# A change to a kernel

A Trainium2 kernel in raw Bass. Each change is traced through the code before it is run; then its result is given, and at the end why.

## The inputs

From the reference program:

~~~python
D_MODEL = 1024
BATCH = 1
SEQ = 512
DEPTH = 1
EPS = 1e-6
HG_HEADS = 8
HG_DK = 128
HG_DV = D_MODEL // HG_HEADS
HG_KW = HG_HEADS * HG_DK
HG_VW = HG_HEADS * HG_DV
HG_CHUNK = 32
CONV_WIDTH = D_MODEL
CONV_K = 31
IN_SIZES = (HG_KW, HG_KW, HG_VW, HG_VW, CONV_WIDTH, CONV_WIDTH, D_MODEL, D_MODEL)
IN_SPLITS = tuple(int(s) for s in np.cumsum(IN_SIZES)[:-1])
N_IN = sum(IN_SIZES)
PEER_HEADS = 8
PEER_NKEYS = 128
PEER_EXPERTS = PEER_NKEYS * PEER_NKEYS
PEER_DQ = 256
PEER_TOPK = 16
PEER_BLOCK = 128
DEPTH_2 = 2
N_MIXERS = 3
HEAD_DIM = 64
BLOCK = 128
D_FF = 4 * D_MODEL
A_HEADS = D_MODEL // HEAD_DIM
A_GROUPS = ((128, 1, 6), (512, 4, 5), (2048, 16, 5))
B_HEADS = D_MODEL // (2 * HEAD_DIM)
C_HEADS = D_MODEL // HEAD_DIM
C_KV_HEADS = 4
C_GROUP = C_HEADS // C_KV_HEADS
GRID_W = 64
ROPE_THETA = 10000.0
AXIS_ROPE_DIM = HEAD_DIM // 2
NUM_BUCKETS = 32
REL_MAX_DISTANCE = 1024
REL_BIAS_HEADS = A_HEADS
_drawn_inputs = setup_inputs
def setup_inputs(seed=0):
    out = dict(first_inputs(seed))
    for name, value in second_inputs(seed + 1).items():
        if name != "x":
            out[name + "_2"] = value
    return out
def setup_inputs(seed=0):
    import zlib
    import numpy as np
    out = dict(_drawn_inputs(seed))
    spreads = {}
    factors = {'ada_b': 2.876,
     'norm1_g': 6.731,
     'hg_norm_g': 8.0,
     'conv_b': 7.927,
     'conv_ln_g': 8.0,
     'conv_ln_b': 8.0,
     'norm2_g': 6.133,
     'norm_mix_g_2': 4.848,
     'norm_final_g_2': 8.237,
     'b_lambda_2': 4.903,
     'b_subln_g_2': 46.441,
     'norm_mlp_g_2': 3.424}
    for name, (base, spread) in spreads.items():
        noise = np.random.default_rng([zlib.crc32(name.encode()), seed]).standard_normal(out[name].shape)
        drawn = base * np.exp(spread * noise) if base else spread * noise
        out[name] = jnp.asarray(drawn.astype(out[name].dtype))
    for name, factor in factors.items():
        out[name] = (out[name] * factor).astype(out[name].dtype)
    return out
~~~

## The kernel

This version passes the check below. Parts that the changes do not touch are left out, as marked.

~~~python
import itertools
from contextlib import ExitStack, contextmanager
import numpy as np
import concourse.bass as bass
from concourse import mybir
from concourse.alu_op_type import AluOpType as ALU
P = 128
T = 512
D = 1024
KT = D // P
TT = T // P
EPS = 1e-6
HEADS = 8
CONV_K = 31
LEVELS = (64, 32, 16, 8, 4, 2, 1)
PEER_HEADS, NKEYS, TOPK = 8, 128, 16
SLOTS = PEER_HEADS * TOPK
# ... lines 18 to 23 stand in the diff
ORDER = (3, 0, 1, 2)
FIRST, HOT, BETWEEN = 24, 24, 12
U_BUFS, V_BUFS = 5, 4
LAMBDA_INIT = 0.8 - 0.6 * float(np.exp(-0.3))
NEG = -1.0e30
LOWEST = -3.0e38
STRIP = T + (TT - 1) * P
RING = 4
BANKS = 4
Q_ADA1, Q_HEADS, Q_GATES, Q_WA, Q_WB, Q_WOUT, Q_WQ, Q_PEER = 0, 2, 6, 10, 11, 12, 13, 15
Q_QKV_A, Q_WO_A, Q_MLP_A = 47, 50, 51
Q_QKV_B, Q_WO_B, Q_MLP_B, Q_END = 59, 62, 63, 71
# ... lines 36 to 45 left out
RS_HEAD, RS_LN, RS_B = 1, 9, 15
SPLIT_NORM = {0: 0, 1: 1, 3: 2, 4: 3, 5: 4, 6: 5}
# ... lines 48 to 53 stand in the diff
    def value(self):
        v = self.count
# ... lines 56 to 58 left out
    def mark(self, ins):
        ins.then_inc(self.sem, 1)
        self.count += 1
    def wait(self):
        self.eng.wait_ge(self.sem, self.value())
    def done(self, ins):
        self.mark(ins)
        self.wait()
# ... lines 67 to 72 left out
    def loop(self, n, per):
        at = self.count
        with self.eng.Fori(0, n) as i:
            self.regs.append((i, per))
            yield i
            self.regs.pop()
        assert self.count - at == per, (self.count - at, per)
        self.count = at + n * per
def build(nc, panels, xT, cols, consts, lmask, keysT, oh, rel, blam, ada_rest, u_rows, v_rows, outT, gdram, adram, btab, strips_dram):
# ... lines 82 to 84 left out
    AX = mybir.AxisListType
    v_, s_, g_, t_ = nc.vector, nc.scalar, nc.gpsimd, nc.tensor
    ctx = ExitStack()
    with ctx:
        def sb(name, shape, dt=F32):
# ... lines 90 to 95 left out
        def sem(name):
            return ctx.enter_context(nc.semaphore(name))
        ps = ctx.enter_context(nc.psum_tensor("ps", [P, 8, 512], F32))
# ... lines 99 to 103 left out
        uT, uT_r = both("uT", [P, KT, T])
        ring, ring_r = both("ring", [P, RING, KT, P])
        high_w = sb("high_w", [P, RING, KT, P], F32R)
        sq, sq_r = both("sq", [P, KT, T])
        st = sb("st", [P, 4, T])
        ms, sr, rt, rstd = (st[:, n, :] for n in range(4))
        with nc.sbuf_tensor("arena", [P, 27520], F32) as arena:
            pass
        parts = [sb(f"part{n}", [P, KT, T], F32R) for n in range(4)]
        between_r = sb("between", [P, 19968 - 4 * KT * T], F32R)
        part_x = sb("part_x", [P, KT, T], F32R)
        sb("rest", [P, 27520 - 19968 - KT * T])
# ... lines 116 to 120 left out
        ident, iota = cst[:, 0:P], cst[:, P:2 * P]
        def view(at, *shape):
            n = int(np.prod(shape))
            a = arena[:, at:at + n]
            if len(shape) == 1:
                return a
            names = "abcd"[:len(shape)]
            return a.rearrange("p (" + " ".join(names) + ") -> p " + " ".join(names),
                               **{names[k]: shape[k] for k in range(1, len(shape))})
        og, cv, sga, sgb = (view(4096 * n, KT, T) for n in range(4))
        og_r, cv_r, sga_r = parts[:3]
        at = 4096
# ... lines 133 to 196 left out
        qT, kT = (view(4096 * n, KT, T) for n in range(2))
        qT_r, kT_r = parts[:2]
        vtok = view(8192, TT, D)
        pb = view(12288, 2, 2, TT, T)
# ... lines 201 to 210 stand in the diff
        nm = sb("nm", [P, 4, TT])
        rz = sb("rz", [P, 2, TT])
        zt = sb("zt", [P, 4, TT])
# ... lines 214 to 219 left out
        w_slot = [sem(f"w_slot{i}") for i in range(RING)]
        hi_ready, lo_ready = sem("hi_ready"), sem("lo_ready")
        gemm_done = sem("gemm_done")
        bank_free = [sem(f"bank_free{i}") for i in range(BANKS)]
# ... lines 224 to 233 left out
        strips_out = sem("strips_out")
# ... lines 235 to 239 left out
        lvl_done, lvl_evac, v_free = sem("lvl_done"), sem("lvl_evac"), sem("v_free")
        o_copied, osq_ready, og_ready = sem("o_copied"), sem("osq_ready"), sem("og_ready")
# ... lines 242 to 248 left out
        hot_ready, gmm_done, g_evac = (sem(n) for n in ("hot_ready", "gmm_done", "g_evac"))
# ... lines 250 to 257 left out
        vt_done, vt_sb = sem("vt_done"), sem("vt_sb")
# ... lines 259 to 271 stand in the diff
        out_done, carried = sem("out_done"), sem("carried")
# ... lines 273 to 316 left out
        def _(pe):
# ... lines 318 to 594 left out
            def attention(s, r, q_qkv, q_wo):
# ... lines 596 to 600 left out
                def token_major(j):
                    pe.wait_ge(bank_free[j % BANKS], 2 * (q_qkv + 2) + j // BANKS + 1)
                    if 8 * s + j >= 2:
                        pe.wait_ge(vt_sb, 8 * s + j - 1)
                    for tt in range(TT):
                        last = t_.transpose(ps[:, 4 + j % 2, tt * P:(tt + 1) * P], vf[:, j % 2, tt * P:(tt + 1) * P], ident)
                    last.then_inc(vt_done, 1)
                for j in range(8):
                    panel(q_qkv + 2, j, (uT_r, sq_r))
                    if j:
                        token_major(j - 1)
                token_major(7)
# ... lines 613 to 627 stand in the diff
                    for hh in range(2):
                        own = slice(64 * hh, 64 * hh + 64)
                        t_.matmul(ps[:, (2 * qt + hh) % BANKS, :], qT[own, n, qt * P:(qt + 1) * P], kT[own, n, :],
                                  start=True, stop=True).then_inc(a["lg_done"], 1)
                def turn(par, src, u, qt):
                    pe.wait_ge(a["pn_ready"], u * 4 + (qt + 1))
                    pe.wait_ge(a["pt_ready"], u * 4 + (qt + 1))
                    for kt in range(TT):
                        last = t_.transpose(ps[:, 4 + qt % 2, kt * P:(kt + 1) * P],
                                            pb[:, par, src, qt, kt * P:(kt + 1) * P], ident)
                    last.then_inc(a["tr_done"], 1)
                def weighted(n, par, hh, u, kt):
# ... lines 640 to 659 stand in the diff
                    if u:
                        pe.wait_ge(b_out, u)
                    for qt in range(TT):
                        last = t_.matmul(ps[:, 7, qt:qt + 1], sq[:, 0, qt * P:(qt + 1) * P], ones[:, 0:1], start=True, stop=True)
                    last.then_inc(stat_done, 1)
                def spread_b(u):
                    pe.wait_ge(rs_sqrt, u + RS_B + 1)
                    for qt in range(TT):
                        last = t_.matmul(ps[:, 7, qt * P:(qt + 1) * P], norm_b[:, 2, qt:qt + 1].to_broadcast([P, P]), ident,
                                         start=True, stop=True)
                    last.then_inc(b_spread, 1)
                def round_b(n):
                    for p in range(TT):
# ... lines 673 to 679 left out
                        for qt in ((), (0,), (1, 2), (3,))[p]:
                            turn(n % 2, 0, n, qt)
                        if p == 2 and n >= 2:
                            spread_b(n - 2)
                    if n == B_HEADS - 1:
# ... lines 685 to 702 stand in the diff
                                             start=True, stop=True)
                    last.then_inc(alb_done, 1)
# ... lines 705 to 727 left out
        def _(act):
# ... lines 729 to 835 left out
            def head(h, hh, q8, ahead, before=True, last=False):
# ... lines 837 to 862 left out
                for n in range(7):
# ... lines 864 to 873 left out
                    s_.activation(db[:, n % 2, :], db[:, n % 2, :], ACT.Exp).then_inc(e_ready, 1)
# ... lines 875 to 880 left out
                if not (isinstance(h, int) and h == HEADS - 1):
# ... lines 882 to 890 stand in the diff
            value_copy(Q_HEADS, 2)
            head(0, 0, Q_HEADS, 2, before=False)
            make_strips(0)
            with act.Fori(0, HEADS // 2 - 2) as i:
# ... lines 895 to 1094 left out
                down(e + 1)
                last_before(5 if s == 1 else 7, e + 2)
# ... lines 1097 to 1104 stand in the diff
                    s_.activation(vtok[:, :, j * P:(j + 1) * P], ps[:, 4 + j % 2, :].rearrange("p (a b) -> p a b", a=TT),
                                  ACT.Copy).then_inc(vt_sb, 1)
                for j in range(24):
# ... lines 1108 to 1110 left out
                        root(RS_NORM[2 if s == 0 else 5], 3 if s == 0 else 6)
                    if j == 1 and s == 0:
# ... lines 1113 to 1119 stand in the diff
                        token_major(j - 17)
                token_major(7)
                def exp(n, par, hh, qt, e=None):
                    act.wait_ge(a["nm_ready"], n * 8 + ((4 * hh + qt if e is None else e) + 1))
                    s_.activation(pb[:, par, hh, qt, :], pb[:, par, hh, qt, :], ACT.Exp, bias=nm[:, 2 * par + hh, qt:qt + 1], scale=-1.0,
                                  accum_out=zt[:, 2 * par + hh, qt:qt + 1]).then_inc(a["p_ready"], 1)
                def turned(to, u, qt):
# ... lines 1127 to 1142 stand in the diff
                    act.wait_ge(a["o_ready"], u + 2)
                    act.wait_ge(stat_done, u + RS_B)
                    s_.activation(sq[:, 0, :], sq[:, 1 + u % 2, :], ACT.Square).then_inc(bsq_ready, 1)
                def high_b(u):
                    act.wait_ge(b_out, u + 1)
                    s_.activation(kT_r[:, u, :], act_out[:, 0, :], ACT.Copy).then_inc(b_high, 1)
                def round_b(n):
                    more = n + 1 < B_HEADS
                    for e in range(2 * TT):
                        if more:
                            exp(n + 1, (n + 1) % 2, e % 2, e // 2, e)
                            if e >= 6 and n + 3 < B_HEADS:
                                strips(2 * n + 6 + e % 2, e % 2)
                        if e == TT - 1 and n:
                            copied_b(n - 1)
                        if e >= TT - 1 and e < 2 * TT - 1:
# ... lines 1159 to 1194 stand in the diff
                else:
                    strips(2, 0)
                    strips(3, 1)
# ... lines 1198 to 1216 left out
        def _(ve):
# ... lines 1218 to 1222 left out
            def carry_waits():
                ve.sem_inc(carried, 1)
# ... lines 1225 to 1672 left out
            S.wait()
            down(0, q + GROUPS - 1, 3)
            norms_2_3()
            def attention(s, q_qkv):
                a = att[s]
                if s:
                    rsqrt(RS_NORM[5], D)
# ... lines 1680 to 1693 stand in the diff
                            S.mark(v_.scalar_tensor_tensor(out=hT[:, k, :], in0=hT[:, k, :], scalar=col("final", k), in1=sr[:],
# ... lines 1695 to 1728 stand in the diff
                    S.done(v_.reciprocal(rz[:, 1, :], z[1]))
                    S.mark(v_.scalar_tensor_tensor(out=zeps[:, n, :], in0=z[0], scalar=EPS, in1=z[0], op0=ALU.mult, op1=ALU.mult))
                    S.done(v_.scalar_tensor_tensor(out=rz[:, 0, :], in0=z[0], scalar=lamc[:, 3:4], in1=rz[:, 1, :],
                                                   op0=ALU.mult, op1=ALU.mult))
                def combine_b(n, qt):
                    v_.scalar_tensor_tensor(out=pb[:, n % 2, 0, qt, :], in0=pb[:, n % 2, 1, qt, :], scalar=rz[:, 0, qt:qt + 1],
                                            in1=pb[:, n % 2, 0, qt, :], op0=ALU.mult, op1=ALU.add).then_inc(a["pn_ready"], 1)
# ... lines 1736 to 1758 left out
                def round_b(n):
                    for e in range(2 * TT):
                        if n + 1 < B_HEADS:
                            if e < 2:
                                strip_wait(n + 1, e)
# ... lines 1764 to 1770 left out
                            root_b(n - 2)
# ... lines 1772 to 1790 stand in the diff
                    S.done(v_.tensor_tensor(gm[:, 1, :], wg[:, 0, :], wg[:, 1, :], ALU.add))
                    S.done(v_.tensor_tensor(gm[:, 1, :], gm[:, 1, :], wg[:, 2, :], ALU.add))
                    S.done(v_.reciprocal(gm[:, 2, :], gm[:, 1, :]))
# ... lines 1794 to 1808 stand in the diff
                    ve.wait_ge(o_high, KT)
                    v_.tensor_tensor(qT_r[:, 7, :], qT[:, 7, :], kT_r[:, 7, :], ALU.subtract).then_inc(a["oT_ready"], 1)
                else:
                    for e in range(2 * TT):
                        if e < 2:
                            strip_wait(0, e)
# ... lines 1815 to 1831 left out
            norm(7, lambda k: col("final2", k))
# ... lines 1833 to 1839 stand in the diff
            for s in (f_ready, lvl_evac, o_copied, att[1]["o_ready"]):
                po.sem_inc(s, 1)
            def low(i, j):
                po.wait_ge(hi_ready, i * RING + (j + 1))
                g_.tensor_tensor(ring_r[:, j], ring[:, j], high_w[:, j], ALU.subtract).then_inc(lo_ready, 1)
            def second_attention():
# ... lines 1846 to 1892 stand in the diff
            at_b = 8 * (Q_WO_B - Q_HEADS) // RING
            at_gates = 8 * (Q_GATES - Q_HEADS) // RING
            with po.Fori(0, at_gates) as i:
# ... lines 1896 to 1899 left out
            for k in range(KT):
                for j in range(RING):
                    if j == 2:
                        po.wait_ge(og_high, k + 1)
                        g_.tensor_tensor(og_r[:, k, :], og[:, k, :], sq_r[:, k, :], ALU.subtract).then_inc(og_low, 1)
# ... lines 1905 to 1929 left out
            for n in range(16 * GROUPS):
                low(at_peer + n // RING, n % RING)
                if n == 14:
                    po.wait_ge(expert_ready, 1)
# ... lines 1934 to 1938 left out
                        gather_v(k)
# ... lines 1940 to 1956 stand in the diff
            low(at_b, RING - 1)
            with po.Fori(0, N_SPLIT // RING - at_b - 1) as i:
                for j in range(RING):
# ... lines 1960 to 1997 left out
    s_, t_ = np.arange(P)[:, None], np.arange(P)[None, :]
# ... lines 1999 to 2009 left out
    h0 = 0
    for g, (win, dil, nh) in enumerate(A_GROUPS):
# ... lines 2012 to 2028 left out
        args.append(nc.dram_tensor(name, a.shape, mybir.dt.from_np(a.dtype), kind="ExternalInput").ap())
# ... lines 2030 to 2032 left out
    btab = nc.dram_tensor("btab", [2, A_HEADS, 1024], F32, kind="Internal").ap()
    strips_dram = nc.dram_tensor("strips_dram", [2 * A_HEADS, P, STRIP], F32, kind="Internal").ap()
# ... lines 2035 to 2039 left out
~~~

## The check

Each version is built for the chip and then run in the instruction-level simulator with its race detector on. The run must end, and the outputs must be finite and agree with the reference within bounds. A version can fail by a data race, a semaphore race, a deadlock, NaN or inf, wrong values, a read of memory that it has not written, or a refusal by the build. The simulator fills memory that was never written with NaN and refuses most reads of bytes that still belong to an earlier tile.

## Change 1, to the kernel above

~~~diff
--- before.py
+++ after.py
@@ -18,6 +18,9 @@
 A_HEADS = 16
 A_GROUPS = ((128, 1, 6), (512, 4, 5), (2048, 16, 5))
 B_HEADS = 8
+CLASSES = 4
+NEAR = A_GROUPS[0][2] // 2
+PAIRS_A = A_HEADS // 2
 GROUPS = 16
 DENSE = T - P
 DENSE_TILES = DENSE // P
@@ -48,6 +51,14 @@
 FOLDED = (3, 4, 5, 6)
 SUMMED = {1: 0, 2: 6, 4: 20, 5: 27, 6: 34, 7: 41}
 SQUARED = {0: 0, 1: 8, 2: 16, 4: 32, 5: 40, 6: 48, 7: 56}
+def keys_of(n, qt):
+    return range(max(0, qt - 1), min(TT, qt + 2)) if n < NEAR else range(qt, qt + 1)
+def by_class(x):
+    return x.rearrange("p (i r) -> p r i", r=CLASSES)
+def classes(x):
+    return x.rearrange("p (r i) -> p r i", r=CLASSES)
+def copies_a(n, e):
+    return 8 * n + e + 1 if n < NEAR else 8 * NEAR + 2 * (n - NEAR) + e % 2 + 1
 class Steps:
     def __init__(self, eng, sem):
         self.eng, self.sem, self.count, self.regs = eng, sem, 0, []
@@ -201,10 +212,7 @@
         strip = view(20480, 2, STRIP)
         strip_b = [strip, sq[:].rearrange("p a b -> p (a b)")[:, 3 * T:3 * T + 2 * STRIP].rearrange("p (a b) -> p a b", a=2)]
         pt = view(22272, 2, TT, T)
-        staged_0 = [between_r[:, T * n:T * n + T] for n in range(6)]
-        staged_in = [[uT_r[:, n, :] for n in range(6)], [uT_r[:, 6, :], uT_r[:, 7, :]] + [sq_r[:, n, :] for n in range(3, 7)]]
         vf = view(22272, 2, T)
-        vs = view(26368, 2, TT, P)
         zs = slot[:, :, 0:A_HEADS * TT].rearrange("p a (b c) -> p a b c", c=TT)
         wg = sb("wg", [P, 3, TT])
         gm = sb("gm", [P, 4, TT])
@@ -259,13 +267,14 @@
         v_copied, v_turned = sem("v_copied"), sem("v_turned")
         g_in = [sem(f"g_in{i}") for i in range(2)]
         hid_ready = [sem(f"hid_ready{i}") for i in range(3)]
-        strip_in = [[sem(f"strip_in{s}{i}") for i in range(2 + 2 * s)] for s in range(2)]
+        strip_in = [[sem(f"strip_in{s}{i}") for i in range(4)] for s in range(2)]
         att = []
         for s in range(2):
             att.append({n: sem(f"{n}_{s}") for n in (
-                "staged", "lg_done", "nm_ready", "p_ready", "pn_ready", "tr_done", "pt_ready", "av_done",
-                "o_ready", "oT_ready", "lse", "v_staged", "zeroed")})
+                "lg_done", "nm_ready", "p_ready", "pn_ready", "tr_done", "pt_ready", "av_done",
+                "o_ready", "oT_ready", "lse")})
         al_ready, alb_done, weighed = sem("al_ready"), sem("alb_done"), sem("weighed")
+        near_lse, near_rows = sem("near_lse"), sem("near_rows")
         o_high, b_spread = sem("o_high"), sem("b_spread")
         b_high, b_out = sem("b_high"), sem("b_out")
         bsq_ready = sem("bsq_ready")
@@ -613,15 +622,68 @@
                 pe.wait_ge(vt_sb, 8 * s + 8)
                 for b in range(BANKS):
                     pe.wait_ge(bank_free[b], 2 * (q_qkv + 3))
-                def logit(n, par, hh, qt):
-                    if qt == 0:
-                        pe.wait_ge(a["staged"], n * 10 + (5 * hh + 5))
-                    if not (isinstance(n, int) and n * 8 + 4 * hh + qt < 4):
-                        pe.wait_ge(a["nm_ready"], n * 8 + (4 * hh + qt - 3))
-                    to = staged_0 if isinstance(n, int) and n == 0 else staged_in[par]
-                    q2, k2, kl = to[hh], to[2 + hh], to[4 + hh]
-                    t_.matmul(ps[:, qt, :], q2[:, qt * P:(qt + 1) * P], k2, start=True, stop=False)
-                    t_.matmul(ps[:, qt, :], q2[:, qt * P:(qt + 1) * P], kl, start=False, stop=True).then_inc(a["lg_done"], 1)
+                def logit_out(n, qt, hh):
+                    if n < NEAR:
+                        return ps[:, (2 * qt + hh) % BANKS, 0:P * len(keys_of(n, qt))]
+                    return ps[:, 2 * ((n + 1) % 2) + hh, qt * P:(qt + 1) * P]
+                def logits_a(n, qt):
+                    free = 8 * n + 2 * qt - 2 if n < NEAR else 8 * NEAR - 2 if n == NEAR else 8 * (n - 1)
+                    if free > 0:
+                        pe.wait_ge(a["nm_ready"], free)
+                    keys = keys_of(n, qt)
+                    for hh in range(2):
+                        own = slice(64 * hh, 64 * hh + 64)
+                        t_.matmul(logit_out(n, qt, hh), qT[own, n, qt * P:(qt + 1) * P], kT[own, n, keys[0] * P:(keys[-1] + 1) * P],
+                                  start=True, stop=True).then_inc(a["lg_done"], 1)
+                def turn_a(n, e):
+                    qt, hh = e // 2, e % 2
+                    pe.wait_ge(a["pn_ready"], 8 * n + e + 1)
+                    if n < NEAR:
+                        if 8 * n + e >= 2:
+                            pe.wait_ge(a["pt_ready"], 8 * n + e - 1)
+                    elif qt == 0:
+                        pe.wait_ge(a["pt_ready"], copies_a(n - 1, 6 + hh))
+                    for i in range(len(keys_of(n, qt))):
+                        to = i if n < NEAR else qt
+                        last = t_.transpose(ps[:, 4 + hh, to * P:(to + 1) * P], pb[:, n % 2, hh, qt, i * P:(i + 1) * P], ident)
+                    if n < NEAR or qt == TT - 1:
+                        last.then_inc(a["tr_done"], 1)
+                def weighted_a(n, hh):
+                    pe.wait_ge(a["pt_ready"], copies_a(n, 6 + hh))
+                    if n:
+                        pe.wait_ge(a["o_ready"], 2 * n + hh - 1)
+                    for qt in range(TT):
+                        keys = keys_of(n, qt)
+                        for kt in keys:
+                            last = t_.matmul(ps[:, 6 + hh, qt * P:(qt + 1) * P], vtok[:, kt, n * P:(n + 1) * P],
+                                             pt[:, hh, kt if n < NEAR else 0, qt * P:(qt + 1) * P],
+                                             start=(kt == keys[0]), stop=(kt == keys[-1]))
+                    last.then_inc(a["av_done"], 1)
+                def round_a(m):
+                    near = m + 1 < NEAR
+                    if m + 1 <= NEAR:
+                        for qt in range(2 if near else TT):
+                            logits_a(m + 1, qt)
+                    if m:
+                        weighted_a(m - 1, 0)
+                    if near:
+                        logits_a(m + 1, 2)
+                    if m:
+                        weighted_a(m - 1, 1)
+                    if near:
+                        logits_a(m + 1, 3)
+                    elif m + 2 < PAIRS_A:
+                        for qt in range(TT):
+                            logits_a(m + 2, qt)
+                    if m == PAIRS_A - 2:
+                        pe.wait_ge(near_lse, 7)
+                        pe.wait_ge(a["nm_ready"], 8 * m + 8)
+                        for qt in range(TT):
+                            last = t_.matmul(ps[:, 2, qt * P:(qt + 1) * P], gm[:, 2, qt:qt + 1].to_broadcast([P, P]), ident,
+                                             start=True, stop=True)
+                        last.then_inc(near_rows, 1)
+                    for e in range(8):
+                        turn_a(m, e)
                 def two_logits(n, qt):
                     if n or qt >= 2:
                         pe.wait_ge(a["nm_ready"], 8 * n + 2 * qt - 2)
@@ -640,20 +702,10 @@
                     if kt == 0:
                         pe.wait_ge(a["pt_ready"], u * 4 + 6)
                         pe.wait_ge(a["o_ready"], u * 1 + 1)
-                        if s == 0:
-                            pe.wait_ge(a["v_staged"], n * 1 + 1)
-                    ins = t_.matmul(ps[:, 6 + (hh if s == 0 else 0), :], vtok[:, kt, n * P:(n + 1) * P] if s else vs[:, par, kt, :],
-                                    pt[:, hh if s == 0 else par, kt, :],
+                    ins = t_.matmul(ps[:, 6, :], vtok[:, kt, n * P:(n + 1) * P], pt[:, par, kt, :],
                                     start=(kt == 0), stop=(kt == TT - 1))
                     if kt == TT - 1:
                         ins.then_inc(a["av_done"], 1)
-                def quarters(i, c, more=True, before=True):
-                    for qt in range(TT):
-                        if more:
-                            logit(i * 2 + (c + 1) // 2, (c + 1) // 2 % 2, (c + 1) % 2, qt)
-                        if before:
-                            weighted(i * 2 + (c - 1) // 2, (c - 1) // 2 % 2, (c - 1) % 2, i * 4 + (c - 1), qt)
-                        turn(c // 2 % 2, c % 2, i * 4 + c, qt)
                 def bstat(u):
                     pe.wait_ge(rs_ms, u + RS_B)
                     pe.wait_ge(bsq_ready, u + 1)
@@ -685,18 +737,13 @@
                         bstat(n - 1)
                 if s == 0:
                     for qt in range(TT):
-                        logit(0, 0, 0, qt)
-                    quarters(0, 0, before=False)
-                    with pe.Fori(0, 3) as i:
-                        for c in range(1, 5):
-                            quarters(i, c)
-                    quarters(3, 1)
-                    quarters(3, 2)
-                    quarters(3, 3, more=False)
-                    for kt in range(TT):
-                        weighted(7, 1, 1, 15, kt)
+                        logits_a(0, qt)
+                    for m in range(PAIRS_A):
+                        round_a(m)
+                    for hh in range(2):
+                        weighted_a(PAIRS_A - 1, hh)
                     pe.wait_ge(al_ready, 1)
-                    pe.wait_ge(a["o_ready"], 18)
+                    pe.wait_ge(a["o_ready"], A_HEADS)
                     for g in range(3):
                         for qt in range(TT):
                             last = t_.matmul(ps[:, 5 + g, qt * P:(qt + 1) * P], wg[:, g, qt:qt + 1].to_broadcast([P, P]), ident,
@@ -882,9 +929,12 @@
                     ada_load(h, 4)
                     ada_load(h, 5)
             def make_strips(c):
-                act.dma_start(strips_dram[8 * c:8 * c + 8],
-                              bass.AP(tensor=btab.tensor, offset=8 * 1024 * c + P - 1, ap=[[1024, 8], [-1, P], [1, STRIP]]))\
-                   .then_inc(strips_out, 16)
+                for first, last in ((0, 2 * NEAR), (2 * NEAR, 8)) if c == 0 else ((8 * c, 8 * c + 8),):
+                    near = first < 2 * NEAR or first >= A_HEADS
+                    step, zero = (1, P - 1) if near else (CLASSES, T - 1)
+                    act.dma_start(strips_dram[first:last],
+                                  bass.AP(tensor=btab.tensor, offset=1024 * first + zero, ap=[[1024, last - first], [-step, P], [1, STRIP]]))\
+                       .then_inc(strips_out, 16)
             act.wait_ge(tab_dram, 16)
             ada_load(0, 0)
             ada_load(0, 1)
@@ -1097,8 +1147,8 @@
             def attention(s, r, q_qkv):
                 a = att[s]
                 def strips(u, hh):
-                    to, landed = (strip, strip_in[0][hh]) if s == 0 else (strip_b[u // 2 % 2], strip_in[1][u % 4])
-                    at = slice(u + s * A_HEADS, u + s * A_HEADS + 1) if isinstance(u, int) else bass.ds(u, 1)
+                    to, landed = strip_b[u // 2 % 2], strip_in[s][u % 4]
+                    at = slice(u + s * A_HEADS, u + s * A_HEADS + 1)
                     act.dma_start(to[:, hh:hh + 1, :], strips_dram[at].rearrange("u p y -> p u y")).then_inc(landed, 16)
                 def token_major(j):
                     act.wait_ge(vt_done, 8 * s + j + 1)
@@ -1113,7 +1163,7 @@
                         root(RS_NORM[3], 4)
                     if j == 2:
                         if s == 0:
-                            act.wait_ge(strips_out, 64)
+                            act.wait_ge(strips_out, 80)
                         strips(0, 0)
                         strips(1, 1)
                     if j > 16:
@@ -1127,16 +1177,56 @@
                     act.wait_ge(a["tr_done"], u * 4 + (qt + 1))
                     s_.activation(pt[:, to, :, qt * P:(qt + 1) * P],
                                   ps[:, 4 + qt % 2, :].rearrange("p (a b) -> p a b", a=TT), ACT.Copy).then_inc(a["pt_ready"], 1)
-                def exps(n, par, hh, more=True):
-                    for qt in range(TT):
-                        exp(n, par, hh, qt)
+                def exp_a(n, e):
+                    par, hh, qt = n % 2, e % 2, e // 2
+                    own = pb[:, par, hh, qt, 0:P * len(keys_of(n, qt))]
+                    act.wait_ge(a["nm_ready"], 8 * n + e + 1)
+                    s_.activation(own, own, ACT.Exp, bias=nm[:, 2 * par + hh, qt:qt + 1], scale=-1.0,
+                                  accum_out=zt[:, 2 * par + hh, qt:qt + 1]).then_inc(a["p_ready"], 1)
+                def turned_a(n, e):
+                    qt, hh = e // 2, e % 2
+                    act.wait_ge(a["tr_done"], copies_a(n, e))
+                    keys = keys_of(n, qt)
+                    if n < NEAR:
+                        s_.activation(pt[:, hh, keys[0]:keys[-1] + 1, qt * P:(qt + 1) * P],
+                                      ps[:, 4 + hh, 0:P * len(keys)].rearrange("p (a b) -> p a b", b=P), ACT.Copy).then_inc(a["pt_ready"], 1)
+                    else:
+                        s_.activation(pt[:, hh, 0, :], ps[:, 4 + hh, :], ACT.Copy).then_inc(a["pt_ready"], 1)
+                def out_a(n, hh):
+                    act.wait_ge(a["av_done"], 2 * n + hh + 1)
+                    rows = slice(64 * hh, 64 * hh + 64)
+                    to, of = qT[rows, n, :], ps[rows, 6 + hh, :]
+                    if n >= NEAR:
+                        to, of = by_class(to), classes(of)
+                    s_.activation(to, of, ACT.Copy).then_inc(a["o_ready"], 1)
+                def near_step(m):
+                    near = slice(0, 2 * NEAR)
+                    if m == 3:
+                        act.wait_ge(near_lse, 1)
+                        s_.activation(zs[:, 2, near], zs[:, 1, near], ACT.Ln).then_inc(near_lse, 1)
+                    elif m == 4:
+                        act.wait_ge(near_lse, 3)
+                        s_.activation(zs[:, 1, near], zs[:, 0, near], ACT.Exp).then_inc(near_lse, 1)
+                    elif m == 5:
+                        act.wait_ge(near_lse, 5)
+                        s_.activation(gm[:, 3, :], wg[:, 0, :], ACT.Ln, scale=1.0 / (2 * NEAR)).then_inc(near_lse, 1)
+                def round_a(m):
+                    more = m + 1 < PAIRS_A
                     if more:
-                        strips(n * 2 + (hh + 2), hh)
-                def out_a(n, hh, u):
-                    act.wait_ge(a["av_done"], u * 1 + 1)
-                    rows = slice(64 * hh, 64 * hh + 64)
-                    s_.activation(qT[rows, bass.ds(n, 1), :] if not isinstance(n, int) else qT[rows, n:n + 1, :],
-                                  ps[rows, 6 + hh, :], ACT.Copy).then_inc(a["o_ready"], 1)
+                        for e in range(4):
+                            exp_a(m + 1, e)
+                    if m:
+                        out_a(m - 1, 0)
+                        out_a(m - 1, 1)
+                    near_step(m)
+                    for e in range(8) if m < NEAR else range(6, 8):
+                        turned_a(m, e)
+                    if more:
+                        for e in range(4, 8):
+                            exp_a(m + 1, e)
+                    if m + 3 < PAIRS_A:
+                        for hh in range(2):
+                            strips(2 * m + 6 + hh, hh)
                 def copied_b(u):
                     act.wait_ge(a["av_done"], u + 1)
                     s_.activation(sq[:, 1 + u % 2, :], ps[:, 6, :], ACT.Copy).then_inc(a["o_ready"], 1)
@@ -1159,36 +1249,24 @@
                             turned(n % 2, n, e - TT + 1)
                         if e == 2 * TT - 1 and n >= 2:
                             high_b(n - 2)
-                def quarters(i, c, more=True, fetch_more=True, old=True):
-                    n, u = i * 2 + c // 2, i * 4 + c
-                    for qt in range(TT):
-                        if more:
-                            exp(i * 2 + (c + 1) // 2, (c + 1) // 2 % 2, (c + 1) % 2, qt)
-                        if qt == 0 and old:
-                            out_a(i * 2 + (c - 2) // 2, c % 2, i * 4 + (c - 2))
-                        turned(c % 2, u, qt)
-                    if more and fetch_more:
-                        strips(i * 4 + (c + 3), (c + 1) % 2)
                 for b in range(BANKS):
                     act.wait_ge(bank_free[b], 2 * (q_qkv + 3))
                 act.wait_ge(vt_sb, 8 * s + 8)
                 if s == 0:
-                    exps(0, 0, 0)
-                    quarters(0, 0, old=False)
-                    quarters(0, 1, old=False)
-                    with act.Fori(0, 2) as i:
-                        for c in range(2, 6):
-                            quarters(i, c)
-                    for c in range(2, 6):
-                        quarters(2, c, fetch_more=c < 5)
-                    quarters(3, 2, fetch_more=False)
-                    quarters(3, 3, more=False)
+                    strips(2, 0)
+                    strips(3, 1)
+                    for e in range(8):
+                        exp_a(0, e)
+                    strips(4, 0)
+                    strips(5, 1)
+                    for m in range(PAIRS_A):
+                        round_a(m)
                     act.wait_ge(a["lse"], 1)
-                    s_.activation(zs[:, 2], zs[:, 1], ACT.Ln).then_inc(a["lse"], 1)
-                    out_a(7, 0, 14)
+                    s_.activation(zs[:, 2, 2 * NEAR:A_HEADS], zs[:, 1, 2 * NEAR:A_HEADS], ACT.Ln).then_inc(a["lse"], 1)
+                    out_a(PAIRS_A - 1, 0)
                     act.wait_ge(a["lse"], 3)
-                    s_.activation(zs[:, 1], zs[:, 0], ACT.Exp).then_inc(a["lse"], 1)
-                    out_a(7, 1, 15)
+                    s_.activation(zs[:, 1, 2 * NEAR - 1:A_HEADS], zs[:, 0, 2 * NEAR - 1:A_HEADS], ACT.Exp).then_inc(a["lse"], 1)
+                    out_a(PAIRS_A - 1, 1)
                     for k in range(KT):
                         act.wait_ge(weighed, k + 1)
                         s_.activation(kT_r[:, k, :], qT[:, k, :], ACT.Copy).then_inc(o_high, 1)
@@ -1680,14 +1758,16 @@
                 for j in range(24):
                     taken(q_qkv, j)
                     bank = ps[:, j % BANKS, :]
+                    turned_to = (qT, kT, vf)[j // 8][:, j % 8 if j < 16 else j % 2, :]
+                    root_row = rstd[:]
+                    if s == 0 and j % 8 >= NEAR:
+                        turned_to, bank, root_row = classes(turned_to), by_class(bank), by_class(root_row)
                     if j < 8:
-                        ins = v_.scalar_tensor_tensor(out=qT[:, j, :], in0=bank, scalar=-0.125, in1=rstd[:], op0=ALU.mult, op1=ALU.mult)
-                    elif j < 16:
-                        ins = v_.tensor_tensor(kT[:, j - 8, :], bank, rstd[:], ALU.mult)
+                        ins = v_.scalar_tensor_tensor(out=turned_to, in0=bank, scalar=-0.125, in1=root_row, op0=ALU.mult, op1=ALU.mult)
                     else:
                         if j >= 18:
                             ve.wait_ge(vt_done, 8 * s + j - 17)
-                        ins = v_.tensor_tensor(vf[:, j % 2, :], bank, rstd[:], ALU.mult)
+                        ins = v_.tensor_tensor(turned_to, bank, root_row, ALU.mult)
                     ins.then_inc(bank_free[j % BANKS], 1)
                     if s == 0 and j == 7:
                         for k in range(KT):
@@ -1695,34 +1775,79 @@
                                                            op0=ALU.mult, op1=ALU.mult))
                         S.wait()
                 def strip_wait(n, hh):
-                    if s:
-                        ve.wait_ge(strip_in[1][2 * (n % 2) + hh], 16 * (n // 2 + 1))
-                    else:
-                        ve.wait_ge(strip_in[0][hh], n * 16 + 16)
+                    ve.wait_ge(strip_in[s][2 * (n % 2) + hh], 16 * (n // 2 + 1))
                 def unit(n, par, hh, qt, e=None):
                     e = 4 * hh + qt if e is None else e
                     ve.wait_ge(a["lg_done"], n * 8 + (e + 1))
                     carry_waits()
                     v_.tensor_tensor_reduce(out=pb[:, par, hh, qt, :], in0=ps[:, e % BANKS, :],
-                                            in1=(strip_b[par] if s else strip)[:, hh, P * (3 - qt):P * (3 - qt) + T], scale=1.0, scalar=-LOWEST,
+                                            in1=strip_b[par][:, hh, P * (3 - qt):P * (3 - qt) + T], scale=1.0, scalar=-LOWEST,
                                             op0=ALU.add, op1=ALU.min,
                                             accum_out=nm[:, 2 * par + hh, qt:qt + 1]).then_inc(a["nm_ready"], 1)
-                def scale(n, par, hh, qt):
-                    ve.wait_ge(a["p_ready"], n * 8 + (4 * hh + qt + 1))
-                    S.done(v_.reciprocal(rz[:, hh, qt:qt + 1], zt[:, 2 * par + hh, qt:qt + 1]))
-                    v_.tensor_scalar(pb[:, par, hh, qt, :], pb[:, par, hh, qt, :], rz[:, hh, qt:qt + 1], None,
-                                     ALU.mult).then_inc(a["pn_ready"], 1)
-                def head_a(n, par, hh):
-                    strip_wait(n, hh)
-                    for qt in range(TT):
-                        unit(n, par, hh, qt)
-                        if qt:
-                            scale(n, par, hh, qt - 1)
-                    scale(n, par, hh, TT - 1)
-                    h = n * 2 + hh
-                    sl = slice(h, h + 1) if isinstance(h, int) else bass.ds(h, 1)
-                    S.mark(v_.tensor_scalar(zs[:, 0, sl, :], nm[:, 2 * par + hh, :].unsqueeze(1), -1.0, None, ALU.mult))
-                    S.mark(v_.tensor_copy(zs[:, 1, sl, :], zt[:, 2 * par + hh, :].unsqueeze(1)))
+                def unit_a(n, e):
+                    par, hh, qt = n % 2, e % 2, e // 2
+                    keys = keys_of(n, qt)
+                    if n < NEAR:
+                        logits = ps[:, e % BANKS, 0:P * len(keys)]
+                        at = P * (3 - qt + keys[0])
+                        bias = strip_b[par][:, hh, at:at + P * len(keys)]
+                    else:
+                        logits = ps[:, 2 * ((n + 1) % 2) + hh, qt * P:(qt + 1) * P]
+                        bias = by_class(strip_b[par][:, hh, 0:T])[:, 0, :]
+                    if n >= 2 and e == 0:
+                        ve.wait_ge(a["tr_done"], copies_a(n - 2, 7))
+                        S.wait()
+                    ve.wait_ge(a["lg_done"], 8 * n + (e + 1 if n < NEAR else 7 + hh))
+                    carry_waits()
+                    v_.tensor_tensor_reduce(out=pb[:, par, hh, qt, 0:P * len(keys)], in0=logits, in1=bias, scale=1.0, scalar=-LOWEST,
+                                            op0=ALU.add, op1=ALU.min,
+                                            accum_out=nm[:, 2 * par + hh, qt:qt + 1]).then_inc(a["nm_ready"], 1)
+                def scales_a(n):
+                    both_heads = slice(2 * (n % 2), 2 * (n % 2) + 2)
+                    ve.wait_ge(a["p_ready"], 8 * n + 8)
+                    S.done(v_.reciprocal(rz[:], zt[:, both_heads, :]))
+                    for e in range(8):
+                        hh, qt = e % 2, e // 2
+                        own = pb[:, n % 2, hh, qt, 0:P * len(keys_of(n, qt))]
+                        v_.tensor_scalar(own, own, rz[:, hh, qt:qt + 1], None, ALU.mult).then_inc(a["pn_ready"], 1)
+                    S.mark(v_.tensor_scalar(zs[:, 0, 2 * n:2 * n + 2, :], nm[:, both_heads, :], -1.0, None, ALU.mult))
+                    S.mark(v_.tensor_copy(zs[:, 1, 2 * n:2 * n + 2, :], zt[:, both_heads, :]))
+                def near_step(m):
+                    near = 2 * NEAR
+                    if m == 2:
+                        S.wait()
+                        ve.sem_inc(near_lse, 1)
+                    elif m == 3:
+                        ve.wait_ge(near_lse, 2)
+                        S.done(v_.tensor_tensor(zs[:, 0, 0:near], zs[:, 0, 0:near], zs[:, 2, 0:near], ALU.add))
+                        S.done(v_.tensor_reduce(gm[:, 0, :], zs[:, 0, 0:near].rearrange("p h q -> p q h"), AX.X, ALU.max))
+                        v_.tensor_tensor(zs[:, 0, 0:near], zs[:, 0, 0:near], gm[:, 0, :].unsqueeze(1).broadcast_to([P, near, TT]),
+                                         ALU.subtract).then_inc(near_lse, 1)
+                    elif m == 4:
+                        ve.wait_ge(near_lse, 4)
+                        v_.tensor_reduce(wg[:, 0, :], zs[:, 1, 0:near].rearrange("p h q -> p q h"), AX.X, ALU.add).then_inc(near_lse, 1)
+                    elif m == 5:
+                        ve.wait_ge(near_lse, 6)
+                        v_.tensor_tensor(gm[:, 2, :], gm[:, 0, :], gm[:, 3, :], ALU.add).then_inc(near_lse, 1)
+                    elif m == 6:
+                        ve.wait_ge(near_rows, 1)
+                        rows = by_class(ps[:, 2, :])
+                        for r in range(CLASSES):
+                            carry_waits()
+                            S.mark(v_.tensor_tensor_reduce(out=vf[:, 0, r * P:(r + 1) * P], in0=rows[:, r, :], in1=ident, scale=1.0, scalar=0.0,
+                                                           op0=ALU.mult, op1=ALU.add, accum_out=zs[:, 0, near - 1, r:r + 1]))
+                def round_a(m):
+                    more = m + 1 < PAIRS_A
+                    if more:
+                        for hh in range(2):
+                            strip_wait(m + 1, hh)
+                        for e in range(4):
+                            unit_a(m + 1, e)
+                    scales_a(m)
+                    if more:
+                        for e in range(4, 8):
+                            unit_a(m + 1, e)
+                    near_step(m)
                 def ratio_b(n):
                     z = [zt[:, 2 * (n % 2) + hh, :] for hh in range(2)]
                     ve.wait_ge(a["p_ready"], 8 * n + 8)
@@ -1772,19 +1897,25 @@
                         if e == 2 * TT - 1 and n >= 2:
                             out_b(n - 2)
                 if s == 0:
-                    with S.loop(4, 4 * 6) as i:
-                        for par in range(2):
-                            for hh in range(2):
-                                head_a(i * 2 + par, par, hh)
+                    for hh in range(2):
+                        strip_wait(0, hh)
+                    for e in range(8):
+                        unit_a(0, e)
+                    for m in range(PAIRS_A):
+                        round_a(m)
                     S.wait()
                     ve.sem_inc(a["lse"], 1)
                     ve.wait_ge(a["lse"], 2)
-                    S.done(v_.tensor_tensor(zs[:, 0], zs[:, 0], zs[:, 2], ALU.add))
-                    S.done(v_.tensor_reduce(gm[:, 0, :], zs[:, 0].rearrange("p h q -> p q h"), AX.X, ALU.max))
-                    v_.tensor_tensor(zs[:, 0], zs[:, 0], gm[:, 0, :].unsqueeze(1).broadcast_to([P, A_HEADS, TT]), ALU.subtract).then_inc(a["lse"], 1)
+                    near = 2 * NEAR
+                    far, rest = slice(near, A_HEADS), slice(near - 1, A_HEADS)
+                    S.done(v_.tensor_tensor(zs[:, 0, far], zs[:, 0, far], zs[:, 2, far], ALU.add))
+                    S.done(v_.tensor_reduce(gm[:, 0, :], zs[:, 0, rest].rearrange("p h q -> p q h"), AX.X, ALU.max))
+                    v_.tensor_tensor(zs[:, 0, rest], zs[:, 0, rest], gm[:, 0, :].unsqueeze(1).broadcast_to([P, A_HEADS - near + 1, TT]),
+                                     ALU.subtract).then_inc(a["lse"], 1)
                     ve.wait_ge(a["lse"], 4)
-                    h0 = 0
-                    for g, (_, _, nh) in enumerate(A_GROUPS):
+                    S.done(v_.tensor_copy(wg[:, 0, :], zs[:, 1, near - 1, :]))
+                    h0 = near
+                    for g, (_, _, nh) in list(enumerate(A_GROUPS))[1:]:
                         S.done(v_.tensor_reduce(wg[:, g, :], zs[:, 1, h0:h0 + nh, :].rearrange("p h q -> p q h"), AX.X, ALU.add))
                         S.done(v_.tensor_scalar(wg[:, g, :], wg[:, g, :], 1.0 / nh, None, ALU.mult))
                         h0 += nh
@@ -1794,15 +1925,15 @@
                     S.done(v_.tensor_scalar(gm[:, 2, :], gm[:, 2, :], float(len(A_GROUPS)), None, ALU.mult))
                     v_.tensor_tensor(wg[:], wg[:], gm[:, 2, :].unsqueeze(1).broadcast_to([P, 3, TT]), ALU.mult).then_inc(al_ready, 1)
                     ve.wait_ge(alb_done, 1)
-                    ve.wait_ge(a["o_ready"], 18)
+                    ve.wait_ge(a["o_ready"], A_HEADS)
                     group_of = [g for g, (_, _, nh) in enumerate(A_GROUPS) for _ in range(nh)]
                     for k in range(KT):
                         g0, g1 = group_of[2 * k], group_of[2 * k + 1]
-                        if g0 == g1:
-                            v_.tensor_tensor(qT[:, k, :], qT[:, k, :], ps[:, 5 + g0, :], ALU.mult).then_inc(weighed, 1)
-                        else:
-                            v_.tensor_tensor(qT[0:64, k, :], qT[0:64, k, :], ps[0:64, 5 + g0, :], ALU.mult)
-                            v_.tensor_tensor(qT[64:P, k, :], qT[64:P, k, :], ps[64:P, 5 + g1, :], ALU.mult).then_inc(weighed, 1)
+                        pieces = ((slice(0, P), g0),) if g0 == g1 else ((slice(0, 64), g0), (slice(64, P), g1))
+                        for rows, g in pieces:
+                            own = by_class(qT[rows, k, :])
+                            last = v_.tensor_tensor(own, own, classes(ps[rows, 5 + g, :]), ALU.mult)
+                        last.then_inc(weighed, 1)
                         if k:
                             ve.wait_ge(o_high, k)
                             v_.tensor_tensor(qT_r[:, k - 1, :], qT[:, k - 1, :], kT_r[:, k - 1, :], ALU.subtract).then_inc(a["oT_ready"], 1)
@@ -1833,7 +1964,7 @@
         @block.gpsimd
         def _(po):
             po.sem_inc(g_evac, 1)
-            for s in (v_free, og_ready, gmm_done, att[0]["pt_ready"], att[1]["pt_ready"], att[0]["o_ready"]):
+            for s in (v_free, og_ready, gmm_done, att[1]["pt_ready"]):
                 po.sem_inc(s, 2)
             for s in bank_free:
                 po.sem_inc(s, 4)
@@ -1846,47 +1977,6 @@
                 a = att[1]
                 for u in range(B_HEADS):
                     low_b(a, u)
-            def first_attention():
-                a = att[0]
-                for b in range(BANKS):
-                    po.wait_ge(bank_free[b], 2 * Q_WO_A)
-                po.wait_ge(vt_sb, 8)
-                stage_v(a, 0)
-                po.wait_ge(lo_ready, 8 * (Q_WO_A - Q_HEADS) + RING - 1)
-                stage_halves(a, 1)
-                stage_v(a, 1)
-                for n in range(6):
-                    po.wait_ge(a["lg_done"], 8 * n + 8)
-                    stage_halves(a, n + 2)
-                    po.wait_ge(a["av_done"], 2 * n + 2)
-                    stage_v(a, n + 2)
-            def stage_halves(a, n):
-                q0, q1, k0, k1, kl0, kl1 = staged_in[n % 2] if n else staged_0
-                rows = slice(0, 64), slice(64, P)
-                done = 10 * n
-                def staged(ins):
-                    ins.then_inc(a["staged"], 1)
-                    po.wait_ge(a["staged"], done)
-                if n:
-                    po.wait_ge(a["v_staged"], n)
-                for hh in range(2):
-                    own, other = rows[hh], rows[1 - hh]
-                    q2, k2, kl = (q0, q1)[hh], (k0, k1)[hh], (kl0, kl1)[hh]
-                    if n < 3:
-                        g_.tensor_tensor(kl[other, :], kT[other, n, :], kT[other, n, :], ALU.subtract).then_inc(a["zeroed"], 1)
-                        po.wait_ge(a["zeroed"], 2 * n + hh + 1)
-                    done += 1
-                    staged(g_.tensor_copy(q2[own, :], qT[own, n, :]))
-                    done += 1
-                    staged(g_.tensor_copy(k2[own, :], kT[own, n, :]))
-                    done += 1
-                    staged(g_.tensor_copy(k2[other, :], kT[own, n, :]))
-                    done += 1
-                    staged(g_.tensor_tensor(q2[other, :], qT[own, n, :], q2[own, :], ALU.subtract))
-                    done += 1
-                    staged(g_.tensor_tensor(kl[own, :], kT[own, n, :], k2[own, :], ALU.subtract))
-            def stage_v(a, n):
-                g_.tensor_copy(vs[:, n % 2], vtok[:, :, n * P:(n + 1) * P]).then_inc(a["v_staged"], 1)
             def low_b(a, u):
                 po.wait_ge(b_high, u + 1)
                 g_.tensor_tensor(qT_r[:, u, :], act_out[:, 0, :], kT_r[:, u, :], ALU.subtract).then_inc(a["oT_ready"], 1)
@@ -1940,17 +2030,9 @@
             with po.Fori(0, at_a - at_peer - 16 * GROUPS // RING) as i:
                 for j in range(RING):
                     low(i + (at_peer + 16 * GROUPS // RING), j)
-            for j in range(RING - 1):
-                low(at_a, j)
-                if j == 0:
-                    po.wait_ge(lo_ready, 8 * (Q_WO_A - Q_HEADS) + 1)
-                    po.wait_ge(bank_free[0], 2 * Q_QKV_A + 3)
-                    stage_halves(att[0], 0)
-            first_attention()
-            low(at_a, RING - 1)
-            with po.Fori(0, at_b - at_a - 1) as i:
+            with po.Fori(0, at_b - at_a) as i:
                 for j in range(RING):
-                    low(i + (at_a + 1), j)
+                    low(i + at_a, j)
             for j in range(RING - 1):
                 low(at_b, j)
             second_attention()
~~~

### Trace

1. Hunks in order.
   - Constants: CLASSES 4, NEAR 6//2 = 3, PAIRS_A 8.
   - Helpers: `keys_of`, `by_class`, `classes`, `copies_a`.
   - Buffers: `staged_*` and `vs` go. `pt` (arena 22272, [2,TT,T]) and `vf` (arena 22272, [2,T]) stay.
   - Semaphores: `strip_in[0]` grows to four; `staged`, `v_staged`, `zeroed` go; `near_lse` and `near_rows` come.
   - PE: `logits_a`, `turn_a`, `weighted_a`, `round_a` on banks 0-3, 4-5, 6-7; near rows in bank 2.
   - ACT: `make_strips` in five DMAs, the strip ring, `exp_a`, `turned_a`, `out_a`, `near_step`.
   - DVE: class-ordered q/k/v writes, `unit_a`, `scales_a`, `near_step`, weights in class order.
   - Pool: initial increments of `att[0]` go, the staging routines go, the `low` loops are merged.

2. Strips. `make_strips(0)` issues two DMAs (heads 0-5 and 6-7), so the total is 16*5 = 80, matching `wait_ge(strips_out, 80)`. A far strip is `btab[511 - 4p + y]`, read at y = 4i, giving 511 + 4(i-p). The near form is 127 - p + 128(3-qt+key block) + offset, which is 511 + key - query. The largest far index used is 511+508 = 1019, below 1024, and the smallest is 3. The extra tail of each row reads a neighbouring head's row but stays in `btab`. Closed.

3. Strip ring. Does a fetch overwrite a strip still in use? Strips 2 and 3 go to `strip_b[1]`, inside `sq`, after ACT's waits on `bank_free` and `vt_sb`, so the QKV panels are over. Strips 4 and 5 follow `exp_a(0,7)`, which waited `nm_ready` 8. Round m fetches pair m+3 after `exp_a(m+1,7)`, which waited 8(m+1)+8, the last use of that slot. The `strip_wait` target 16*(n//2+1) matches one DMA per semaphore per two pairs. Closed.

4. Logit banks. Near unit index 8n+2qt+hh uses bank (2qt+hh)%4; the wait 8n+2qt-2 covers the unit four earlier for hh=1. Pair 3 uses banks 0 and 1 and waits 22, covering units 20 and 21. Pair 4 uses banks 2 and 3 and waits 24; pair 5 waits 32. For far pairs DVE waits `8n+7+hh`, the last of that head's four matmuls, so PE has left that bank. The near rows use bank 2 after `nm_ready` 56, when pair 6 (banks 2, 3) has been read; pair 7 is in banks 0 and 1. Closed.

5. Removed initial increments. `turn_a` waits `pt_ready` 8n+e-1 for the same bank's previous copy, index 8n+e-2. The first far pair waits `copies_a(2, 6+hh)` = 23+hh, and later ones 24+2(n-4)+hh+1. `weighted_a(n,hh)` waits `o_ready` 2n+hh-1, which is the count at `out_a(n-1,hh)`. No old bias of 2 is left in these counts, and the final 16 = A_HEADS fits. Closed.

6. `pb`, `zt`, `nm` reuse. `unit_a(n,0)` for n >= 2 waits `tr_done` `copies_a(n-2,7)` and `S.wait()`. `scales_a(n-2)` had waited `p_ready` 8(n-2)+8. The second user of each parity therefore starts after transposes, exps and the `zs` copies. Closed.

7. `near_lse`. DVE raises it to 1 at m=2 after `S.wait()`. ACT gives 2 at m=3, DVE 3, ACT 4 at m=4, DVE 5, ACT 6 at m=5, DVE 7. PE waits 7 in round 6. Each wait has one possible incrementer. Could it deadlock? DVE's step 5 needs ACT's step 5, behind `out_a(4,*)`, which needs `weighted_a(4,*)` in PE's round 5. PE's round 6 comes later. No cycle.

8. Token order. Far pairs store class r, position i; `vtok` block r then holds class r, since `turned_to` is `classes(vf)`. `keys_of` gives (qt), so each class attends within itself; `out_a` restores token order through `by_class`. DVE's step 6 takes the diagonal of `rows[:, r, :]`, giving the near logsumexp of token 4p+r at `zs[:,0,5,r]`. The final weights and `classes(ps[...])` agree with this. The values are consistent.

9. The scratch of DVE's step 6: `out=vf[:, 0, r * P:(r + 1) * P]`. Who else holds those bytes? `vf` is `view(22272, 2, T)`, so `vf[:,0,:]` is arena 22272..22783. `pt` is `view(22272, 2, TT, T)`, so `pt[:,0,0,:]` is also 22272..22783. Far pairs use exactly that block for head 0: ACT writes `pt[:, hh, 0, :]` in `turned_a`, and PE reads `pt[:, hh, 0, ...]` in `weighted_a`. Is pair 6's copy ordered against the scratch writes?

10. The scratch's side. DVE round 6 runs `unit_a(7,0..3)`, `scales_a(6)`, `unit_a(7,4..7)`, then `ve.wait_ge(near_rows, 1)` and the four reduces. PE raises `near_rows` in round 6 after `weighted_a(5,0)` and `weighted_a(5,1)`. So pair 5's reads are over before the scratch is written; the Trainium skill's TensorE page states that matmuls start and complete in program order.

11. The other side. After `near_rows`, PE runs `turn_a(6,e)`, whose waits are `pn_ready` 49..56 from `scales_a(6)` and the earlier `pt_ready`. Neither waits for DVE's step 6. ACT in round 6 runs `exp_a(7,0..3)`, `out_a(5,*)`, an empty `near_step(6)`, then `turned_a(6,6)`, waiting `tr_done` 24+6+0+1 = 31, and writes arena 22272..22783. Its `exp_a(7,*)` waits concern `nm_ready` of `unit_a`, which precedes step 6. PE's round 7 begins with `weighted_a(6,0)`, waiting `pt_ready` 31 and `o_ready` 11, and reads the same bytes.

12. Can something else close it? The reduces end in `S.mark` and raise DVE's own step semaphore; printed ACT and PE lines of these rounds wait on no such semaphore. `carry_waits` raises `carried`; it stands on DVE before each reduce and cannot make ACT or PE wait for a reduce's completion. In the reverse direction DVE waits only for `near_rows`, raised before `turn_a(6,0)`, hence before ACT's copy. Neither direction is ordered. The skill's overview says engines run in parallel and unsynchronised access to one memory is a hazard. This is a write against a write (DVE and ACT), and a DVE write against a PE read.

13. Remaining places. `near_step` on ACT reads `wg[:,0,:]` after `near_lse` 5, and DVE rewrites `wg[:,0]` only after `lse` 4. `vf` in QKV and `pt` of pair 0 are separated by ACT's `vt_sb` wait. Pool's merged `low` loops cover `at_a` to `at_b` as before. Operands of the new instructions stay in SBUF or PSUM for DVE and ACT, with at most one PSUM tensor input each. Nothing earlier fails.

14. Weighing. Counts, banks and token order close. The scratch in `vf[:,0,:]` lies on the live `pt[:,0,0,:]` of pair 6 with no order either way, so it is a race whatever the timing; if the writes fell badly, wrong values would follow, but the race detector meets the conflict first. The forecast is a data race in the first attention's sixth round.

Verdict before the run: it fails with a data race (chance of passing: 6 in 100).

### Result

The version failed with a data race.

~~~text
RaceCondition: Single-core race (core 0)
WRITE(arena) without proper synchronization with prior op WRITE(arena) which is DVE instruction #2992, but this WRITE is only synchronized with DVE instructions through #2980.
Prior Instruction I-23233 : DVE TENSOR_TENSOR_REDUCE out=[dt.float32@arena_set+22272:[[27520, 128], [1, 128]], dt.float32@slot_set+20:[[384, 128], [1, 1]]] in=[dt.float32@ps_set+1024:[[4096, 128], [4, 128]], dt.float32@cst_set:[[256, 128], [1, 128]], 0, 1] isa_opcode=174 verify=True op_name=TENSOR_TENSOR_REDUCE rd1_en=True subdim=0 shape=CustomDveShape.TTSS imm2=0.0 row=1 perf_max=0 stateful=False 
Current Instruction I-16552 : ACT Activation wait:S[tr_done_0]>=31 out=[dt.float32@arena_set+22272:[[27520, 128], [1, 512]]] in=[dt.float32@ps_set+2048:[[4096, 128], [1, 512]], 0, 1, 0] func=ActivationFunctionType.Copy  update:S[pt_ready_0]++1
~~~

## Trying a fix

Trace steps 9 to 12 found this. The prior write, DVE at arena 22272, is the r = 0 reduce of near_step(6); the current one, waiting tr_done_0 >= 31, is turned_a(6, 6) filling the 512 columns of pt[:, 0, 0, :]. The scratch needs bytes that far pairs leave alone.

~~~diff
--- before.py
+++ after.py
@@ -1835,5 +1835,5 @@
                         for r in range(CLASSES):
                             carry_waits()
-                            S.mark(v_.tensor_tensor_reduce(out=vf[:, 0, r * P:(r + 1) * P], in0=rows[:, r, :], in1=ident, scale=1.0, scalar=0.0,
+                            S.mark(v_.tensor_tensor_reduce(out=vf[:, 1, r * P:(r + 1) * P], in0=rows[:, r, :], in1=ident, scale=1.0, scalar=0.0,
                                                            op0=ALU.mult, op1=ALU.add, accum_out=zs[:, 0, near - 1, r:r + 1]))
                 def round_a(m):
~~~

vf[:, 1, :] is arena 22784 to 23295, which is pt[:, 0, 1, :]. Only near pairs use it, last in weighted_a(2, 0), and near_rows comes after that read. Far pairs touch only 22272 to 22783 and 24320 to 24831. No count or space changes. The remaining risk is a later fault that the first stop hid, perhaps in the final weights or in left-out lines. Chance of passing: 85 in 100.

The patched version passed the check.

The run confirms that moving the scratch ends the reported conflict and that no second fault follows; the patched version was not run on a chip. It cures the fault and gives up no overlap or part of the change. The forecast's "Only near pairs use it" is false: `vf[:, j % 2, :]` also holds odd value columns there during the QKV panels. `pt[:, 1, 1, :]`, idle for far pairs too, was another place.

## Why change 1 failed

Two engines may write the same bytes only if a wait orders one write after the other, throwaway output included. The check's race detector applies that rule, and the Trainium skill's overview page calls unsynchronised access to one memory a real hazard.

Before the change no DVE scratch lay in `pt` during these rounds. A chip can be harmed: a reduce landing after the copy leaves products with `ident` where `weighted_a(6, 0)` reads probabilities (not run).

The trace in hindsight. Steps 9 to 12 decided it. The missing order from DVE's write to ACT's copy is in the message; the missing order the other way rests on the printed waits.

Three phrases are off. Step 2's "each row" is too wide: the strip of a far head ends in row p at 511 - 4p + 895, which passes 1023 only for p up to 95, and a near one ends at 1022 - p. Step 14 says "the first attention's sixth round"; the reduces stand in `round_a(6)`, the seventh of eight. Step 8's "near logsumexp" is loose: `scale=1.0 / (2 * NEAR)` makes the row the log of the mean over the six near heads, which is why `wg[:, 0, :]` needs no later division by the number of heads.

Steps 2 to 8 are borne out as far as the patched version passes with those lines unchanged. Step 11's PE read against the DVE write is not named by the message; the patch removes that overlap too, since it is the same scratch.

To carry over. When a change gives an instruction a throwaway output in an aliased arena view, list every view over those bytes and check that a wait orders the scratch write against the next writer and reader, not only against the previous reader.
